# A change to a kernel

A Trainium2 kernel in raw Bass. Each change is traced through the code before it is run; then its result is given, and at the end why.

## The inputs

From the reference program:

~~~python
D_MODEL = 1024
BATCH = 1
SEQ = 256
DEPTH = 1
PLE_DIM = 256
N_DIFF_HEADS = 8
DIFF_HEAD_DIM = 64
DIFF_V_DIM = 2 * DIFF_HEAD_DIM
N_RET_HEADS = 4
RET_KEY_DIM = 128
RET_VAL_DIM = 2 * RET_KEY_DIM
D_FF = 4 * D_MODEL
Q_BLOCK = 128
RET_CHUNK = 128
EPS = 1e-6
DIFF_QK_W = N_DIFF_HEADS * 2 * DIFF_HEAD_DIM
DIFF_V_W = N_DIFF_HEADS * DIFF_V_DIM
RET_QK_W = N_RET_HEADS * RET_KEY_DIM
RET_V_W = N_RET_HEADS * RET_VAL_DIM
IN_SPLITS = (DIFF_QK_W, DIFF_QK_W, DIFF_V_W,
             RET_QK_W, RET_QK_W, RET_V_W, RET_V_W,
             D_MODEL, D_MODEL)
D_IN = sum(IN_SPLITS)
D_MIX = D_MODEL
MLA_HEADS = 8
MLA_NOPE = 64
MLA_ROPE = 32
MLA_V = 64
MLA_Q_RANK = 384
MLA_KV_RANK = 256
ROPE_BASE = 10000.0
MOBA_HEADS = 8
MOBA_HEAD_DIM = 64
MOBA_BLOCK = 256
MOBA_TOPK = 3
D_FF_2 = 2816
FFN_RES = 0.5
NEG_INF = -1e30
IN_SPLITS_2 = (MLA_Q_RANK, MLA_KV_RANK, MLA_ROPE,
             MOBA_HEADS * MOBA_HEAD_DIM, MOBA_HEADS * MOBA_HEAD_DIM, MOBA_HEADS * MOBA_HEAD_DIM)
def setup_inputs(seed=0):
    out = dict(first_inputs(seed))
    for name, value in second_inputs(seed + 1).items():
        if name != "x":
            out[name + "_2"] = value
    return out
def setup_inputs(seed=0):
    import zlib
    import numpy as np
    out = dict(_drawn_inputs(seed))
    spreads = {}
    factors = {'g_mix': 2.747,
     'lam_k1': 4.012,
     'lam_q2': 4.191,
     'g_diff_sub': 6.138,
     'g_ret_sub': 8.0,
     'g_mlp': 3.106,
     'g_ple': 200.0,
     'ffn1_norm_2': 6.52,
     'mix_norm_2': 6.453,
     'mla_q_norm_2': 8.0,
     'mla_kv_norm_2': 8.0,
     'ffn2_norm_2': 7.572,
     'final_norm_2': 20.45}
    for name, (base, spread) in spreads.items():
        noise = np.random.default_rng([zlib.crc32(name.encode()), seed]).standard_normal(out[name].shape)
        drawn = base * np.exp(spread * noise) if base else spread * noise
        out[name] = __import__('jax').numpy.asarray(drawn.astype(out[name].dtype))
    for name, factor in factors.items():
        out[name] = (out[name] * factor).astype(out[name].dtype)
    return out
~~~

## The kernel

This version passes the check below. Parts that the changes do not touch are left out, as marked.

~~~python
import math
from contextlib import ExitStack
import numpy as np
import concourse.bass as bass
from concourse import mybir
P = 128
D, TB, SEQ = 1024, 2, 256
KT = D // P
EPS = 1e-6
BIG = 1e30
RAW_SLOTS, HI_SLOTS = 6, 4
UNIT = 2048
HALF = 512
# ... lines 14 to 16 left out
DH, DHD = 8, 64
# ... lines 18 to 20 left out
IN_CB = 16
# ... lines 22 to 24 left out
MH, NOPE, ROPE, MV = 8, 64, 32, 64
QR, KVR = 384, 256
# ... lines 27 to 30 left out
U0, _n = {}, 0
for _name, _count in UNITS:
    U0[_name] = _n
# ... lines 34 to 38 left out
CB_IN2, CB_UQ, CB_UKV = IN_CB, IN_CB + len(IN2), IN_CB + len(IN2) + 2
# ... lines 40 to 46 left out
def unit_width(u):
# ... lines 48 to 51 left out
    if U0["uq"] <= u < U0["ukv"]:
        return 3 * QR
    return UNIT
def work_batches():
# ... lines 56 to 62 stand in the diff
            order += [("rv", k - 12)]
    order += [("ya", 0, 1)]
    order += [("ya", 1, h) for h in range(2)]
    order += [("yr", tb, h) for tb in range(TB) for h in range(2)]
    order += [("m", tb, h) for tb in range(TB) for h in range(2)]
    order += [("mlp", tb, h) for tb in range(TB) for h in range(2)]
    order += [("p",)]
# ... lines 70 to 76 stand in the diff
            order += [(kind + "v", j)]
    order += [("ffn2", tb, h) for tb in range(TB) for h in range(2)]
    return {name: n for n, name in enumerate(order)}
def score_maps():
    order = [("d", 0, 0), ("d", 0, 1)]
    for k in range(6, IN_CB):
        if k - 5 < DH:
            order += [("d", k - 5, 0), ("d", k - 5, 1)]
        if 11 <= k < 15:
            order += [("r", k - 11)]
    order += [("b", h) for h in range(BH)] + [("l", h) for h in range(MH)]
    return {name: n for n, name in enumerate(order)}
WB, SM = work_batches(), score_maps()
# ... lines 90 to 95 left out
SOFT = {("d", h, c): 2 * h + c for h in range(DH) for c in range(2)}
SOFT.update({("b", h): 2 * DH + h for h in range(BH)})
SOFT.update({("l", h): 2 * DH + BH + h for h in range(MH)})
SPLIT, LOW, _n, _m = {}, {}, 0, 0
for _name in WB:
    if _name[0] in COLUMN:
        SPLIT[_name], LOW[_name] = _n, _m
        _n, _m = _n + BLOCKS, _m + BLOCKS - 1
    elif _name[0] in ("p", "ya", "m", "ff", "f1", "f2", "cq", "ckv"):
        SPLIT[_name] = _n
# ... lines 106 to 112 stand in the diff
    return 2.0 ** (-8.0 * (h + 1) / 8)
def two_blocks(nc, x_d, p_d, g_mix, w_in, lam_q1, lam_k1, lam_q2, lam_k2, g_diff, g_ret, w_bd, w_br, w_out,
               g_mlp, w_ff1, w_ff2, g_ple, w_pg, w_pl, g_fin1, pos_d, g_ffn1, w_g1, w_u1, w_d1, g_mix2,
# ... lines 116 to 121 left out
    def sb(name, shape, dt=f32, where=None):
        size = (2 if dt == bf16 else 4) * int(np.prod(shape[1:]))
# ... lines 124 to 127 left out
        return nc.alloc_sbuf_tensor_at(name, shape, dt, offset=where)
# ... lines 129 to 176 left out
    L, aT0, aT1, bias0, bias1 = lay(named["hB_hi"], ("L", [P, 4, 384]), ("aT0", [P, 384]), ("aT1", [P, 384]),
                                    ("bias0", [P, 384]), ("bias1", [P, 384]))
    decay0, decay1 = lay(named["bias1"] + 4 * 384, ("decay0", [P, 384]), ("decay1", [P, 384]))
    aT, bias, decay, sT = [aT0, aT1], [bias0, bias1], [decay0, decay1], [sT0, sT1]
    fT0, fT1, act_r, act_f, pl_s, sg, pT0, pT1, p_sb, gain_mid, fE0, fE1 = lay(
# ... lines 182 to 188 left out
    (mq_tm, mk_tm, mv, mqT, mkT, cq, ckv, q_tm, k_tm, v_tm, qT, kT, pos_k, posdist, kr) = lay(
        arena, ("mq_tm", [P, TB, 512]), ("mk_tm", [P, TB, 512]), ("mv", [P, TB, 512]), ("mqT", [P, 4, SEQ]),
        ("mkT", [P, 4, SEQ]), ("cq", [P, TB, QR]), ("ckv", [P, TB, KVR + ROPE]),
        ("q_tm", [P, TB, MH, MQ]), ("k_tm", [P, TB, MH, MQ]), ("v_tm", [P, TB, MH, MV]),
        ("qT", [MQ, MH, SEQ]), ("kT", [MQ, MH, SEQ]), ("pos_k", [P, SEQ]), ("posdist", [P, 384]),
        ("kr", [P, TB, ROPE]))
# ... lines 195 to 204 left out
    bank = [ctx.enter_context(nc.psum_tensor(f"bank{i}", [P, HALF], f32)) for i in range(8)]
# ... lines 206 to 209 left out
    work = lambda name: bank[6 + WB[name] % 2]
# ... lines 211 to 213 left out
    def sem(name):
        sems[name] = ctx.enter_context(nc.semaphore(name))
        return sems[name]
# ... lines 217 to 222 left out
    lo_ready = sem("lo_ready")
# ... lines 224 to 236 left out
    work_done = sem("work_done")
    work_out = [sem("work_out0"), sem("work_out1")]
    split_hi = sem("split_hi")
    proj_done, proj_out = sem("proj_done"), sem("proj_out")
# ... lines 241 to 243 left out
    act_turned, turned_hi, turned_lo = sem("act_turned"), sem("turned_hi"), sem("turned_lo")
    up_done, act_ready, up_out = sem("up_done"), sem("act_ready"), sem("up_out")
# ... lines 246 to 252 stand in the diff
    yr_src = sem("yr_src")
    lam_prod, lam_exp = sem("lam_prod"), sem("lam_exp")
    pl_done, pl_out, pg_sig = sem("pl_done"), sem("pl_out"), sem("pg_sig")
    csq, c_src = sem("csq"), sem("c_src")
    pos_ready, ang_ready, trig_ready = sem("pos_ready"), sem("ang_ready"), sem("trig_ready")
    rot_ready, kr_ready = sem("rot_ready"), sem("kr_ready")
# ... lines 259 to 264 stand in the diff
    x_gain, mean_part, mean_ready, scaled = (sem(n) for n in ("x_gain", "mean_part", "mean_ready", "scaled"))
    out_done = sem("out_done")
    def unit_view(buf, n, cols):
        return buf[:, 0:n * cols].rearrange("p (t n) -> p t n", n=cols)
    block = ctx.enter_context(nc.Block())
    @block.sync
    def _(sp):
        def load(u, pieces, turns=0):
            if u >= RAW_SLOTS:
                sp.wait_ge(unit_used, u - RAW_SLOTS + 1 + 12 * turns)
            for dst, w in pieces:
                sp.dma_start(dst, w).then_inc(raw_in[u % RAW_SLOTS], 16)
        def narrow(u, w, kt0, n, c0, cols, turns=0):
# ... lines 278 to 306 left out
        for cb in range(IN_CB):
# ... lines 308 to 329 left out
        def gated(u, w_g, w_u, w_d):
# ... lines 331 to 333 left out
            def step(i, r=0, turns=0):
# ... lines 335 to 345 left out
        for n, (c0, cols) in enumerate(IN2):
# ... lines 347 to 380 left out
    def _(pe):
# ... lines 382 to 387 left out
        def products(outs, h, kt0, n, tb, u, cols, first, last, du=0, t0=0, operand=None):
            if u > 1:
                pe.wait_ge(lo_ready, u + 1 + du)
            for t in range(t0, n):
# ... lines 392 to 395 left out
                elif u < 2:
                    pe.wait_ge(lo_ready, u + 1)
# ... lines 398 to 402 left out
        def work_free(n, dw=0):
            if n >= 2:
                pe.wait_ge(work_out[n % 2], n // 2 + dw)
        def turn(name, blocks, dw=0):
            work_free(WB[name], dw)
            col = 0
            for blk in blocks:
                rows, cols = blk.shape[0], blk.shape[-1]
                mm = pe.transpose(work(name)[0:cols, col:col + rows], blk, ident)
                col += rows
            mm.then_inc(work_done, 1)
        def turned(name, dw=0):
            n = WB[name]
            pe.wait_ge(work_out[n % 2], n // 2 + 1 + dw)
# ... lines 417 to 421 left out
        def turn_rows(name, buf, tb, halves=range(2)):
            for h in halves:
# ... lines 424 to 429 left out
                turn((name, tb, h), [buf[:, tb, (4 * h + j) * P:(4 * h + j + 1) * P] for j in range(4)])
        def src_turn(name, tb):
            turn_rows(name, x if name in X_SUM else src, tb)
        def narrow_block(out, name, u, tb, cols, middle=None):
# ... lines 434 to 450 left out
        def apply_weights(name, a, v, cols):
            b = work(name)
            work_free(WB[name])
# ... lines 454 to 466 stand in the diff
                pe.wait_ge(qk_turned, len(BY_VEC))
            pe.wait_ge(score_out, SM["r", h] - 1)
# ... lines 469 to 472 left out
        def ret_out(h):
            pe.wait_ge(score_out, SM["r", h] + 1)
            pe.wait_ge(proj_out, copies(10))
            apply_weights(("rv", h), sT[h % 2], [vr[:, tb, h * RV:(h + 1) * RV] for tb in range(TB)], RV)
        def mix_turn(tb, half):
            pe.wait_ge(x_in[2 * tb + half], 16)
            turn(("mix", tb, half), [x[:, tb, (4 * half + j) * P:(4 * half + j + 1) * P] for j in range(4)])
        def gain_turn(n):
            pe.transpose(bank[4][:, 32 * n:32 * n + 32], g_rows[n][0:32, :], ident[0:32, 0:32]).then_inc(g_turned, 1)
        def first_products(t0, t1):
            out = proj(0, 0)[:, :]
            for t in range(t0, t1):
# ... lines 485 to 496 left out
                else:
                    pe.wait_ge(lo_ready, 1)
# ... lines 499 to 507 left out
        for cb in range(IN_CB):
            u = U0["in"] + 2 * cb
            if cb >= 2:
                pe.wait_ge(proj_out, copies(cb - 1))
            if cb == 0:
                sums = [[proj(0, tb)[:, :]] for tb in range(TB)]
                pe.wait_ge(x_in[0], 16)
                for n in range(BLOCKS):
                    mm = pe.transpose(first_bank(n), x[:, 0, n * P:(n + 1) * P], ident)
                    if n % 2:
                        mm.then_inc(work_done if n > 1 else first_turned, 1)
# ... lines 519 to 541 left out
                gain_turn(2)
            if cb == 5:
                pe.wait_ge(g_ready, 2)
# ... lines 545 to 551 stand in the diff
                    ret_scores(cb - 11)
                diff_out(cb - 6)
            if cb >= 12:
# ... lines 555 to 563 left out
        def square_product(name, h, u0, operand, before=None, steps=()):
            steps = dict(steps)
            for tb in range(TB):
                acc_free(name, tb)
                for j in range(4):
                    if j % 2 == 0 and operand not in COLUMN:
                        turned((operand, tb, j // 2))
# ... lines 571 to 582 left out
        pe.wait_ge(proj_out, copies(IN_CB))
# ... lines 584 to 589 left out
        def ff_up0(u0, norm):
            out = [up(0, 0)[:, :]]
            products(out, hA, 0, 4, 0, u0, HALF, True, False, operand=norm)
            turn_rows(norm, x, 1, (0,))
            products(out, hA, 4, 2, 0, u0 + 1, HALF, False, False, operand=norm)
# ... lines 595 to 604 stand in the diff
                    if j == 0 and i == 1:
                        acc_free(name, 1)
                    if j == 0 and i > 2:
                        pe.wait_ge(up_out, 2 * steps - 1 + tb + 2 * di)
# ... lines 609 to 615 left out
        turn(("p",), [p_sb[:, tb, k * P:(k + 1) * P] for k in range(2) for tb in range(TB)])
        def relu_up(i):
            u = U0["ff"] + (2 if i == 1 else 4 * (i - 1))
            for j in range(2):
                for tb in range(TB):
                    if j == 0 and i == 1:
                        acc_free("ff", 1)
                    if j == 0 and i > 2:
                        pe.wait_ge(up_out, 2 * (i - 1) + tb + 1)
# ... lines 625 to 628 left out
        def relu_down(i, tb, j):
            pe.wait_ge(f_ready, i + 1)
            if i == j == 0:
                acc_free("ff", tb)
                pe.wait_ge(up_out, 2 + 2 * tb)
# ... lines 634 to 644 left out
        pe.wait_ge(up_out, 2 * (last + 1))
# ... lines 646 to 652 left out
        for tb in range(TB):
# ... lines 654 to 664 left out
        def gated(name, norm, base):
            u, n = U0[name], FF2 // SUB
            ff_up0(u, norm)
            def down(v, i, tb, r=0, first=False, last=False):
                pe.wait_ge(turned_lo, TURNED[name] + i + 1 + 4 * r)
                return products([acc(tb, c)[:, :] for c in range(2)], fT, 2 * (i % 2), 2, tb, v, D, first, last,
                                12 * r)
            def step(i, r=0):
                v = u + 4 + 3 * (i - 2)
                ff_up(name, v, i, base + i, 12 * r, 4 * r)
                for tb in range(TB):
                    if i == 2:
                        acc_free(name, tb)
                        pe.wait_ge(up_out, 2 * base + 2 + 2 * tb)
# ... lines 679 to 692 left out
            else:
                pe.wait_ge(turned_lo, TURNED[name] + n)
                pe.wait_ge(lo_ready, v + 2)
# ... lines 696 to 705 left out
        def head_scores(kind, h):
            if kind == "b":
                half = slice(h % 2 * BD, h % 2 * BD + BD)
                scores(("b", h), mqT[half], mkT[half], h // 2)
            else:
                scores(("l", h), qT, kT, h)
        def pair(kind, j, beside, between=None):
            if between:
                between()
# ... lines 715 to 717 left out
            for h in (2 * j, 2 * j + 1):
                m = SOFT[kind, h]
                pe.wait_ge(a_ready, m - 2 * DH + 1)
                turn((kind + "a", h), [L[:, m % 4, b * P:(b + 1) * P] for b in range(3)])
            beside()
            name = (kind + "v", j)
            b = work(name)
            work_free(WB[name])
            for h in (2 * j, 2 * j + 1):
                turned((kind + "a", h))
                v = [mv[:, tb, h * BD:(h + 1) * BD] if kind == "b" else v_tm[:, tb, h, :] for tb in range(TB)]
                a, y = aT[h % 2], b[h % 2 * BD:(h % 2 + 1) * BD]
# ... lines 730 to 747 stand in the diff
                pe.wait_ge(proj_out, copies(cb - 1))
            if n == 0:
                pe.wait_ge(acc_out, 2 * ACC["f1"] + 1)
# ... lines 751 to 754 left out
            else:
                for j in range(2):
                    for tb in range(TB):
# ... lines 758 to 762 left out
                        if (n, j, tb) in between:
                            between[n, j, tb]()
        def queries(n):
            cb = CB_UQ + n
            pe.wait_ge(proj_out, copies(cb - 1))
            for tb in range(TB):
                turned(("cq", tb))
                mm = products([proj(cb, tb)[:, 0:QR]], cT, 0, 3, tb, U0["uq"] + n, QR, True, True)
                mm.then_inc(unit_used if tb else proj_done, 1)
        def keys_values(tb):
            pe.wait_ge(proj_out, copies(CB_UKV))
# ... lines 774 to 777 left out
        def turn_heads(buf, pairs=range(MH // 2)):
            for j in pairs:
                for n, (h, tb) in enumerate((h, tb) for h in (2 * j, 2 * j + 1) for tb in range(TB)):
                    mm = pe.transpose(bank[j][0:MQ, n * P:(n + 1) * P], buf[:, tb, h, :], ident)
                mm.then_inc(heads_done, 1)
        def turn_queries():
            pe.wait_ge(rot_ready, 2)
            pe.wait_ge(proj_out, copies(CB_UKV) + 2)
# ... lines 786 to 795 left out
        def output(n, tb, t0=0, t1=2):
            if n == 0:
                pe.wait_ge(proj_out, copies(CB_UKV) + 1 + tb)
            pe.wait_ge(cat_ready, n + 1)
            return products([acc(tb, c)[:, :] for c in range(2)], hA, 2 * O2_ROWS[n], t1, tb, U0["o2"] + n, D,
                            n == 0, n == 3 and t1 == 2, t0=t0)
        def output_step(n, tb):
# ... lines 803 to 810 stand in the diff
        queries(1)
        pe.wait_ge(proj_out, copies(CB_IN2 + 5))
# ... lines 813 to 833 left out
    def _(act):
# ... lines 835 to 844 left out
        def split(name, di=0):
            act.wait_ge(work_done, WB[name] + 1 + 2 * di)
            (dst, _), b = rows_of(name)
            if name[0] not in COLUMN:
                act.activation(dst, b, ACT.Copy).then_inc(split_hi, 1)
# ... lines 850 to 852 left out
            for n in range(BLOCKS):
                act.activation(dst[:, n, :], b[:, n, :], ACT.Copy, scale=g_col[:, c0 + n:c0 + n + 1]).then_inc(split_hi, 1)
# ... lines 855 to 878 left out
        def proj_copy(cb):
            dst = [(qk_tm[cb % 2], 0)] * 4 + [(va, 0), (va, HALF)] + [(qk_tm[cb % 2], 0)] * 2
# ... lines 881 to 883 left out
            buf, c0 = dst[cb]
            for tb in range(TB):
                proj_ready(cb, tb, U0["in"] + 2 * cb + 1)
                f = ACT.Sigmoid if cb > 12 else ACT.Copy
                act.activation(buf[:, tb, c0:c0 + HALF], proj(cb, tb)[:, :], f, scale=inv_rms("mix", tb))\
                   .then_inc(proj_out, 1)
# ... lines 890 to 895 left out
        def weights_copy(name, h):
            n = WB[name, h]
            act.wait_ge(work_done, n + 1)
            act.activation(aT[h % 2][:, :], work((name, h))[:, 0:384], ACT.Copy).then_inc(work_out[n % 2], 1)
        def diff_y(h):
            n = WB["v", h]
            act.wait_ge(work_done, n + 1)
# ... lines 903 to 905 left out
            y.then_inc(work_out[n % 2], 1)
        def ret_y(h):
            n = WB["rv", h]
            act.wait_ge(work_done, n + 1)
            act.activation(yr[:, :, h * RV:(h + 1) * RV], work(("rv", h))[:, :].rearrange("p (t n) -> p t n", n=RV),
                           ACT.Copy).then_inc(work_out[n % 2], 1)
# ... lines 912 to 921 left out
        def first_split(n):
# ... lines 923 to 925 left out
            else:
                act.wait_ge(work_done, 1)
# ... lines 928 to 940 left out
        hi(2)
        squares("mix", 0)
# ... lines 943 to 950 stand in the diff
                act.activation(ga[:, :, 0:HALF], ga[:, :, 0:HALF], ACT.Sigmoid).then_inc(gates_ready, 1)
            if k == IN_CB:
                split(("ya", 0, 0))
            if step >= 0:
                proj_copy(step)
            if k < IN_CB:
                hi(2 * k + 3)
            if 6 <= step < 14:
                diff_y(step - 6)
            if step >= 12:
                ret_y(step - 12)
            if k == IN_CB:
                split(("ya", 0, 1))
            if step == 5:
                act.wait_ge(lam_prod, 2)
                act.activation(lam_s[:, 2:4], lam_s[:, 0:2], ACT.Exp).then_inc(lam_exp, 1)
            if 5 <= step < 13:
                for c in range(2):
                    exps(SOFT["d", step - 5, c], SM["d", step - 5, c])
# ... lines 970 to 991 left out
        def step_ready(i, tb, last_unit, di=0, du=0):
            if tb == 0:
                act.wait_ge(up_done, i + 1 + di)
# ... lines 995 to 1009 left out
        for tb in range(TB):
# ... lines 1011 to 1062 left out
        def gated(name, norm, base):
            u, n = U0[name], FF2 // SUB
            def silu(i, tb, r=0):
                step_ready(base + i, tb, u + (1, 3)[i] if i < 2 else u + 3 * i - 1, 4 * r, 12 * r)
                act.activation(act_r[:, tb, 0:SUB], up(tb, i)[:, 0:SUB], ACT.Silu, scale=inv_rms(norm, tb))\
                   .then_inc(act_ready, 1)
            def turned_split(i, r=0):
                act.wait_ge(act_turned, TURNED[name] + i + 1 + 4 * r)
                act.activation(fT[0][:, 2 * (i % 2):2 * (i % 2) + 2, :], act_T[:, :, :], ACT.Copy).then_inc(turned_hi, 1)
# ... lines 1072 to 1075 left out
            turned_split(0)
            hi(u + 6)
            silu(1, 0)
            silu(1, 1)
            def step(i, r=0):
                v = u + 4 + 3 * (i - 2)
# ... lines 1082 to 1091 stand in the diff
                    step(i, r)
            hi(u + 33)
            act.wait_ge(unit_used, u + 31)
            turned_split(n - 1)
            hi(u + 34)
        gated("f1", "ffn1", DFF // HALF)
        def in2_copy(n):
            buf, cols = [(cq, QR), (ckv, KVR + ROPE), (mq_tm, 512), (mk_tm, 512), (mv, 512)][n]
            for tb in range(TB):
                proj_ready(CB_IN2 + n, tb, U0["in2"] + 2 * n + 1)
                act.activation(buf[:, tb, :], proj(CB_IN2 + n, tb)[:, 0:cols], ACT.Copy, scale=inv_rms("mix2", tb))\
                   .then_inc(proj_out, 1)
        def cat_split(n):
            b = WB[("l" if n < 2 else "b") + "v", 2 * (n % 2) + 1]
            for k in (b - 3, b):
                act.wait_ge(work_out[k % 2], k // 2 + 1)
            act.activation(hA[0][:, 2 * n:2 * n + 2, :], yT[:, 2 * n:2 * n + 2, :], ACT.Copy).then_inc(cat_hi, 1)
        def pair(kind, j, last):
            weights_copy(kind + "a", 2 * j)
            if not last:
                for h in (2 * j + 2, 2 * j + 3):
                    exps(SOFT[kind, h], SM[kind, h])
# ... lines 1114 to 1119 left out
        for n in range(1, 5):
# ... lines 1121 to 1126 left out
            if n == 2:
                act.wait_ge(proj_out, copies(CB_IN2 + 2))
# ... lines 1129 to 1142 left out
        def queries_copy():
            for tb in range(TB):
                proj_ready(CB_UQ, tb, U0["uq"])
                act.activation(q_tm[:, tb, 0:4, :], proj(CB_UQ, tb)[:, 0:QR].rearrange("p (h c) -> p h c", c=MQ), ACT.Copy,
                               scale=rsc[:, tb:tb + 1]).then_inc(proj_out, 1)
        def keys_values_copy(tb):
# ... lines 1149 to 1154 left out
            kv.then_inc(proj_out, 1)
# ... lines 1156 to 1170 left out
        for tb in range(TB):
# ... lines 1172 to 1215 left out
    def _(vec):
        chain = [0]
        def link(ins):
            chain[0] += 1
            ins.then_inc(vec_step, 1)
            vec.wait_ge(vec_step, chain[0])
        def lo(u, du=0):
            if u >= N_UNITS:
                return
            vec.wait_ge(hi_ready, u + 1 + du)
            w = unit_width(u)
            vec.tensor_tensor(w_lo[u % RAW_SLOTS][:, 0:w], raw[u % RAW_SLOTS][:, 0:w],
                              w_hi[u % HI_SLOTS][:, 0:w].bitcast(f32), ALU.subtract).then_inc(lo_ready, 1)
        def lo_half(u, n):
# ... lines 1230 to 1233 left out
            if n:
                t.then_inc(lo_ready, 1)
        def split(name, di=0):
# ... lines 1237 to 1240 left out
            vec.wait_ge(split_hi, SPLIT[name] + 1 + 2 * di)
            vec.tensor_tensor(dst, b, hi.bitcast(f32), ALU.subtract).then_inc(work_out[WB[name] % 2], 1)
        def low_blocks(name, blocks):
# ... lines 1244 to 1246 left out
            for n in blocks:
                vec.scalar_tensor_tensor(out=dst[:, n, :], in0=b[:, n, :], scalar=g_col[:, c0 + n:c0 + n + 1],
                                         in1=hi[:, n, :].bitcast(f32), op0=ALU.mult, op1=ALU.subtract)\
                   .then_inc(norm_lo if n < BLOCKS - 1 else work_out[WB[name] % 2], 1)
# ... lines 1251 to 1264 left out
        def logits(name, b, scale):
            m = SOFT[name]
            vec.wait_ge(score_done, SM[name] + 1)
            for tb, c in enumerate((slice(0, P), slice(P, 384))):
                t = vec.tensor_tensor_reduce(out=L[:, m % 4, c], in0=score(name)[:, c], in1=b[:, c], scale=-scale,
                                             scalar=3e38, op0=ALU.add, op1=ALU.min, accum_out=mn[:, m, tb:tb + 1])
            t.then_inc(score_out, 1)
        def qk_turn(cb, quarters):
            vec.wait_ge(proj_out, copies(cb + 1))
            dst, b0 = {0: (qaT, 0), 1: (qaT, 4), 2: (kaT, 0), 3: (kaT, 4), 6: (qrT, 0), 7: (krT, 0)}[cb]
            whole = qk_tm[cb % 2][:, :, :].rearrange("p t (b j f) -> p t b j f", j=4, f=32)
            there = dst[:, b0:b0 + 4, :].rearrange("p b (t a c) -> p t b a c", a=4, c=32)
            for a in quarters:
                for j in range(4):
                    t = vec.transpose(there[32 * j:32 * j + 32, :, :, a, :], whole[32 * a:32 * a + 32, :, :, j, :])
            if quarters[-1] == 3:
# ... lines 1281 to 1285 left out
        def combine(h):
            m = 2 * h
            vec.wait_ge(exp_ready, m + 2)
            link(vec.reciprocal(rsm[:, m:m + 2, :], sm[:, m:m + 2, :]))
            link(vec.scalar_tensor_tensor(out=qc[:, h, :], in0=rsm[:, m + 1, :], scalar=neglam[:, 0:1],
                                          in1=sm[:, m, :], op0=ALU.mult, op1=ALU.mult))
            for tb, c in enumerate((slice(0, P), slice(P, 384))):
# ... lines 1293 to 1299 stand in the diff
            for tb in range(TB):
                y = buf[:, tb, h * width:(h + 1) * width]
# ... lines 1302 to 1307 left out
        def first_piece(n):
# ... lines 1309 to 1313 left out
            vec.tensor_tensor(w_lo[u][:, cols], raw[u][:, cols], w_hi[u][:, cols].bitcast(f32), ALU.subtract)\
               .then_inc(lo_ready if n in (3, 5) else first_lo, 1)
# ... lines 1316 to 1320 left out
        def first_low(n):
            vec.wait_ge(split_hi, n + 2)
            for k in (n, n + 1):
                vec.scalar_tensor_tensor(out=hA[1][:, k, 0:P], in0=first_bank(k), scalar=g_col[:, k:k + 1],
                                         in1=hA[0][:, k, 0:P].bitcast(f32), op0=ALU.mult, op1=ALU.subtract)\
                   .then_inc(norm_lo if k < BLOCKS - 1 else work_out[0], 1)
# ... lines 1327 to 1339 left out
        for k in range(IN_CB):
            step = k - 1
# ... lines 1342 to 1351 left out
            if step < 4 and step in BY_VEC:
                qk_turn(step, range(2))
            if 5 <= step < 13:
                diff_logits(step - 5)
            if 11 <= step < 15:
                h = step - 11
# ... lines 1358 to 1361 left out
            if k - 1 in POOL_LOW:
                vec.wait_ge(lo_ready, 2 * k + 3)
            lo(2 * k + 3)
            if step < 4 and step in BY_VEC:
                qk_turn(step, range(2, 4))
            if 6 <= step < 14:
                head_squares("v", step - 6, src, P, DH, ssy, ysq, vjunk)
            if step >= 12:
                head_squares("rv", step - 12, yr, RV, RH, ssr, rsq, rjunk)
            if step == 5:
                vec.wait_ge(lam_exp, 1)
                link(vec.tensor_tensor(lam_s[:, 0:1], lam_s[:, 3:4], lam_s[:, 2:3], ALU.subtract))
# ... lines 1374 to 1379 stand in the diff
                vec.wait_ge(ystd, 1)
                vec.wait_ge(gd_in, 16)
                for n in range(2 * TB):
                    y = src[:, n // 2, n % 2 * HALF:(n % 2 + 1) * HALF].rearrange("p (h c) -> p h c", c=P)
                    r = rsy[:, n * DH // 2:(n + 1) * DH // 2]
                    link(vec.tensor_tensor(y, y, r.unsqueeze(2).to_broadcast([P, DH // 2, P]), ALU.mult))
# ... lines 1386 to 1389 left out
            if k not in POOL_LOW:
# ... lines 1391 to 1398 left out
        for tb in range(TB):
            y = yr[:, tb, :].rearrange("p (h c) -> p h c", c=RV)
            r = rsr[:, tb * RH:(tb + 1) * RH]
            link(vec.tensor_tensor(y, y, r.unsqueeze(2).to_broadcast([P, RH, RV]), ALU.mult))
# ... lines 1403 to 1409 left out
        vec.wait_ge(proj_out, copies(IN_CB))
# ... lines 1411 to 1442 left out
        def square(i, tb, r=0):
            vec.wait_ge(act_ready, 2 * i + tb + 1 + 6 * r)
            vec.scalar_tensor_tensor(out=act_f[:, tb, :], in0=up(tb, i)[:, :], scalar=0.0, in1=act_r[:, tb, :],
                                     op0=ALU.max, op1=ALU.mult).then_inc(up_out, 1)
# ... lines 1447 to 1450 left out
        def relu_turn(i):
            vec.wait_ge(up_out, 2 * i + 2)
            whole = act_f[:, :, :].rearrange("p t (k j f) -> p t k j f", j=4, f=32)
            there = relu_T[:, :, :].rearrange("p k (t a c) -> p t k a c", a=4, c=32)
# ... lines 1455 to 1458 left out
        def relu_low(i):
            vec.wait_ge(f_hi, i + 1)
            hi, dst = (t[:, :, :] for t in (fT, fE)[i % 2])
            vec.tensor_tensor(dst, relu_T[:, :, :], hi.bitcast(f32), ALU.subtract).then_inc(f_ready, 1)
        relu_turn(0)
        relu_low(0)
        vec.wait_ge(lo_ready, U0["ff"] + 6)
        lo(U0["ff"] + 6)
        for tb in range(TB):
            square(1, tb)
        relu_turn(1)
        for i in range(2, DFF // HALF):
# ... lines 1471 to 1478 left out
            if i == 2:
                vec.wait_ge(lo_ready, v + 5)
# ... lines 1481 to 1504 left out
        def mid_norm(tb):
# ... lines 1506 to 1508 left out
            vec.wait_ge(work_done, WB["ffn1", tb, 1] + 1)
# ... lines 1510 to 1521 left out
        def gated(name, norm_in, base, norm_out):
            u, n = U0[name], FF2 // SUB
            def multiply(i, tb, r=0):
                n = SQ[norm_in, tb]
                vec.wait_ge(act_ready, 2 * (base + i) + tb + 1 + 8 * r)
                vec.scalar_tensor_tensor(out=act_f[:, tb, 0:SUB], in0=up(tb, i)[:, SUB:2 * SUB], scalar=rs[:, n:n + 1],
                                         in1=act_r[:, tb, 0:SUB], op0=ALU.mult, op1=ALU.mult).then_inc(up_out, 1)
            def turn_act(i, r=0):
                vec.wait_ge(up_out, 2 * (base + i) + 2 + 8 * r)
                whole = act_f[:, :, 0:SUB].rearrange("p t (k j f) -> p t k j f", j=4, f=32)
                there = act_T[:, :, :].rearrange("p k (t a c) -> p t k a c", a=4, c=32)
                for a in range(4):
                    for j in range(4):
                        t = vec.transpose(there[32 * j:32 * j + 32, :, :, a, :], whole[32 * a:32 * a + 32, :, :, j, :])
                t.then_inc(act_turned, 1)
            def turned_low(i, r=0):
                vec.wait_ge(turned_hi, TURNED[name] + i + 1 + 4 * r)
                hi, dst = (t[:, 2 * (i % 2):2 * (i % 2) + 2, :] for t in fT)
                vec.tensor_tensor(dst, act_T[:, :, :], hi.bitcast(f32), ALU.subtract).then_inc(turned_lo, 1)
# ... lines 1541 to 1544 left out
            turned_low(0)
            vec.wait_ge(lo_ready, u + 6)
# ... lines 1547 to 1549 left out
            def step(i, r=0):
                v = u + 4 + 3 * (i - 2)
                turn_act(i - 1, r)
# ... lines 1553 to 1564 stand in the diff
                    step(i, r)
            turn_act(n - 1)
            turned_low(n - 1)
# ... lines 1568 to 1652 left out
        def normalize(kind, h):
# ... lines 1654 to 1656 left out
            for tb, c in enumerate((slice(0, P), slice(P, 384))):
                t = vec.tensor_scalar(L[:, m % 4, c], L[:, m % 4, c], rsm[:, m, tb:tb + 1], None, ALU.mult)
# ... lines 1659 to 1662 left out
        def pair_y(kind, j):
            n = WB[kind + "v", j]
            vec.wait_ge(work_done, n + 1)
            vec.tensor_copy(yT[:, j + (4 if kind == "b" else 0), :], work((kind + "v", j))[:, 0:SEQ])\
               .then_inc(work_out[n % 2], 1)
# ... lines 1668 to 1671 left out
        def pair(kind, j, last):
            if not last:
                next_pair(kind, j + 1)
            n = WB[kind + "a", 2 * j + 1]
            vec.wait_ge(work_done, n + 1)
            vec.tensor_copy(aT[1][:, :], work((kind + "a", 2 * j + 1))[:, 0:384]).then_inc(work_out[n % 2], 1)
        def heads_copy(first, buf, pairs=(0, 2)):
            for j in pairs:
# ... lines 1680 to 1691 stand in the diff
        trig_pairs()
        lo(U0["in2"] + 5)
        vec.wait_ge(csq, 4)
        vec.wait_ge(gain_in, GAIN["c"])
        for tb in range(TB):
            for n, (buf, c0, cols) in enumerate(((cq, 0, QR), (ckv, QR, KVR))):
                vec.tensor_tensor(buf[:, tb, 0:cols], buf[:, tb, 0:cols], gain[:, c0:c0 + cols], ALU.mult)\
                   .then_inc(c_src, 1)
        lo(U0["in2"] + 6)
# ... lines 1701 to 1716 stand in the diff
        normalize_pair("b", 0)
        vec.wait_ge(cstd, 1)
        vec.wait_ge(proj_out, copies(CB_UQ + 1))
        for tb in range(TB):
            if tb == 0:
                vec.wait_ge(proj_done, CB_UQ + 2)
            else:
                vec.wait_ge(unit_used, U0["uq"] + 2)
            vec.tensor_scalar(q_tm[:, tb, 4:8, :], proj(CB_UQ + 1, tb)[:, 0:QR].rearrange("p (h c) -> p h c", c=MQ),
                              rsc[:, tb:tb + 1], None, ALU.mult).then_inc(proj_out, 1)
# ... lines 1727 to 1775 left out
    def _(pool):
        chain = [0]
        def link(ins):
            chain[0] += 1
            ins.then_inc(pool_step, 1)
            pool.wait_ge(pool_step, chain[0])
# ... lines 1782 to 1795 left out
        def low(u):
            pool.wait_ge(hi_ready, u + 1)
            pool.wait_ge(lo_ready, u)
            w = unit_width(u)
            pool.tensor_tensor(w_lo[u % RAW_SLOTS][:, 0:w], raw[u % RAW_SLOTS][:, 0:w],
                               w_hi[u % HI_SLOTS][:, 0:w].bitcast(f32), ALU.subtract).then_inc(lo_ready, 1)
        def head_bias(k, base, slope, scale):
            pool.tensor_scalar(bias[k % 2][:, :], base, slope / scale, 1.0, ALU.mult, ALU.mult).then_inc(bias_ready, 1)
        pool.memset(nhalf[:, :], -0.5).then_inc(nhalf_ready, 1)
        pool.wait_ge(nhalf_ready, 1)
        def gain_rows(n, *rows):
            for k, g in enumerate(rows):
# ... lines 1808 to 1819 left out
        for k in POOL_LOW[:4]:
            low(2 * k + 4)
        pool.wait_ge(mask_in, 16)
        for h in range(DH):
# ... lines 1824 to 1831 stand in the diff
        pool.wait_ge(ysq, TB * DH)
        inverse_rms(ssy[:, :], msy[:, :], rsy[:, :], P).then_inc(ystd, 1)
# ... lines 1834 to 1841 left out
        for n in (5, 7, 8):
            low(U0["ff"] + n)
# ... lines 1844 to 1846 left out
        for tb in range(TB):
# ... lines 1848 to 1851 left out
        for tb in range(TB):
# ... lines 1853 to 1857 left out
            link(inverse_rms(ss[:, n:n + 1], ms[:, n:n + 1], rs[:, n:n + 1], D))
            pool.tensor_tensor(rs[:, n:n + 1], rs[:, n:n + 1], rs[:, m:m + 1], ALU.mult).then_inc(rstd_ready, 1)
        for n in (5, 7):
            low(U0["f1"] + n)
# ... lines 1862 to 1864 left out
        def block_bias(h):
            if h >= 2:
                pool.wait_ge(score_out, SM["b", h - 2] + 1)
# ... lines 1868 to 1877 stand in the diff
        pool.wait_ge(kr_ready, 1)
        for n in range(2):
            four = slice(n * MH // 2, (n + 1) * MH // 2)
            q_rot = q_tm[:, :, four, NOPE:MQ]
            pool.wait_ge(proj_out, copies(CB_UQ + n + 1))
            rotate(pool, link, q_rot, q_rot, rot_t[:, :, four, :], heads(cos2), heads(sin2)).then_inc(rot_ready, 1)
# ... lines 1884 to 1888 left out
        for n in (5, 7):
            low(U0["f2"] + n)
# ... lines 1891 to 1934 left out
~~~

## The check

Each version is built for the chip and then run in the instruction-level simulator with its race detector on. The run must end, and the outputs must be finite and agree with the reference within bounds. A version can fail by a data race, a semaphore race, a deadlock, NaN or inf, wrong values, a read of memory that it has not written, or a refusal by the build. The simulator fills memory that was never written with NaN and refuses most reads of bytes that still belong to an earlier tile.

## Change 1, to the kernel above

~~~diff
--- before.py
+++ after.py
@@ -56,7 +56,7 @@
     order = [("mix", 0, 0), ("mix", 1, 0), ("mix", 0, 1), ("mix", 1, 1)]
     for k in range(IN_CB):
         if 6 <= k < 14:
-            order += [("a", k - 6), ("v", k - 6)]
+            order += [("v", k - 6)]
         if k == IN_CB - 1:
             order += [("ya", 0, 0)]
         if 12 <= k:
@@ -70,7 +70,7 @@
     order += [("ple", tb, h) for tb in range(TB) for h in range(2)]
     order += [("ffn1", tb, h) for tb in range(TB) for h in range(2)]
     order += [("mix2", tb, h) for tb in range(TB) for h in range(2)]
-    order += [("mq", tb) for tb in range(TB)] + [("cq", 0), ("cq", 1), ("ckv",)] + [("mk", tb) for tb in range(TB)]
+    order += [("cq", 0), ("cq", 1), ("ckv",)]
     for kind in "bl":
         for j in range(BH // 2):
             order += [(kind + "a", 2 * j), (kind + "a", 2 * j + 1)]
@@ -106,7 +106,7 @@
         _n += 1
 TURNED = {"f1": 0, "f2": FF2 // SUB}
 BY_VEC = (0, 1, 2, 3, 6, 7)
-POOL_LOW = (1, 2, 3, 4, 6, 7)
+POOL_LOW = (1, 2, 3, 4, 6, 7, 8, 9, 10, 11, 12, 13)
 def copies(cb):
     return 2 * cb
 def alibi(h):
@@ -246,7 +246,6 @@
     score_done, score_out = sem("score_done"), sem("score_out")
     bias_ready = sem("bias_ready")
     exp_ready = sem("exp_ready")
-    comb_ready = sem("comb_ready")
     ysq, rsq = sem("ysq"), sem("rsq")
     ystd, rstd_r, cstd = sem("ystd"), sem("rstd_r"), sem("cstd")
     gates_ready = sem("gates_ready")
@@ -259,6 +258,8 @@
     heads_done = sem("heads_done")
     heads_out = [sem("heads_out0"), sem("heads_out1")]
     k_full = sem("k_full")
+    a_turned = sem("a_turned")
+    m_turned = sem("m_turned")
     a_ready, cat_hi, cat_ready = sem("a_ready"), sem("cat_hi"), sem("cat_ready")
     vec_step, pool_step = sem("vec_step"), sem("pool_step")
     last_half, half_added, half_squared = sem("last_half"), sem("half_added"), sem("half_squared")
@@ -454,13 +455,9 @@
             pe.matmul(b[:, 0:cols], a[:, 0:P], v[0], start=True, stop=True)
             pe.matmul(b[:, cols:2 * cols], a[:, P:2 * P], v[0], start=True, stop=False)
             pe.matmul(b[:, cols:2 * cols], a[:, 2 * P:384], v[1], start=False, stop=True).then_inc(work_done, 1)
-        def diff_turn(h):
-            pe.wait_ge(comb_ready, h + 1)
-            w = L[:, SOFT["d", h, 1] % 4, :]
-            turn(("a", h), [w[:, j * P:(j + 1) * P] for j in range(3)])
         def diff_out(h):
             pe.wait_ge(proj_out, copies(6))
-            turned(("a", h))
+            pe.wait_ge(a_turned, h + 1)
             apply_weights(("v", h), aT[h % 2], [va[:, tb, h * P:(h + 1) * P] for tb in range(TB)], P)
         def ret_scores(h):
             if h == 0:
@@ -545,7 +542,6 @@
                 pe.wait_ge(qk_turned, 4)
                 diff_scores(0)
             if 6 <= cb < 14:
-                diff_turn(cb - 6)
                 if cb < 13:
                     diff_scores(cb - 5)
                 else:
@@ -595,10 +591,6 @@
             turn_rows(norm, x, 1, (1,))
             products(out, hA, 4, 4, 0, u0 + 1, HALF, False, True, t0=2, operand=norm).then_inc(up_done, 1)
             narrow_block(up(1, 0)[:, :], norm, u0, 1, HALF)
-        def ff_turn(name, i, done, cols, di=0, blocks=range(TB)):
-            for tb in blocks:
-                pe.wait_ge(up_out, done - 1 + tb + 2 * di)
-                turn((name, i, tb), [act_f[:, tb, j * P:(j + 1) * P] for j in range(cols // P)], di)
         def ff_up(name, u, i, steps, du=0, di=0):
             for j in range(2):
                 for tb in range(TB):
@@ -730,18 +722,13 @@
                 pe.matmul(y[:, 0:SEQ], v[0], a[:, 0:SEQ], start=True, stop=False, skip_group_check=True)
                 mm = pe.matmul(y[:, P:SEQ], v[1], a[:, SEQ:384], start=False, stop=True, skip_group_check=True)
             mm.then_inc(work_done, 1)
-        def heads_turn(name, buf, n):
-            pe.wait_ge(proj_out, copies(CB_IN2 + n + 1))
-            for tb in range(TB):
-                turn((name, tb), [buf[:, tb, b * P:(b + 1) * P] for b in range(4)])
         def cq_turn():
             pe.wait_ge(c_src, 4)
             for tb in range(TB):
                 turn(("cq", tb), [cq[:, tb, k * P:(k + 1) * P] for k in range(3)])
         def ckv_turn():
             turn(("ckv",), [ckv[:, tb, k * P:(k + 1) * P] for k in range(2) for tb in range(TB)])
-        between = {(3, 1, 1): lambda: heads_turn("mq", mq_tm, 2), (4, 0, 0): cq_turn, (4, 0, 1): ckv_turn,
-                   (4, 1, 0): lambda: heads_turn("mk", mk_tm, 3)}
+        between = {(4, 0, 0): cq_turn, (4, 0, 1): ckv_turn}
         for n, (_, cols) in enumerate(IN2):
             cb, u = CB_IN2 + n, U0["in2"] + 2 * n
             if n >= 2:
@@ -803,8 +790,7 @@
             mm = output(n, tb)
             if tb:
                 mm.then_inc(unit_used, 1)
-        for tb in range(TB):
-            turned(("mk", tb))
+        pe.wait_ge(m_turned, 2)
         for h in range(2):
             head_scores("b", h)
         queries(0)
@@ -943,8 +929,6 @@
         squares("mix", 1)
         for k in range(IN_CB + 1):
             step = k - 1
-            if 6 <= step < 14:
-                weights_copy("a", step - 6)
             if k == 14:
                 act.wait_ge(proj_out, copies(13))
                 act.activation(gr[:, :, :], gr[:, :, :], ACT.Silu).then_inc(gates_ready, 1)
@@ -1082,10 +1066,15 @@
                 if i > 2:
                     hi(v + 2, r)
                 hi(v + 3, r)
-                turned_split(i - 1, r)
+                if i > 2:
+                    turned_split(i - 1, r)
                 hi(v + 4, r)
+                if i == 2:
+                    act.wait_ge(up_out, 2 * base + 4)
                 for tb in range(TB):
                     silu(i, tb, r)
+                if i == 2:
+                    turned_split(1)
             step(2)
             with act.Fori(0, 2) as r:
                 for i in range(3, 7):
@@ -1293,7 +1282,16 @@
                 t = vec.scalar_tensor_tensor(out=L[:, (m + 1) % 4, c], in0=L[:, (m + 1) % 4, c],
                                              scalar=qc[:, h, tb:tb + 1], in1=L[:, m % 4, c],
                                              op0=ALU.mult, op1=ALU.add)
-            t.then_inc(comb_ready, 1)
+            link(t)
+        def weights_turn(h):
+            if h >= 2:
+                vec.wait_ge(work_done, WB["v", h - 2] + 1)
+            whole = L[:, (2 * h + 1) % 4, :].rearrange("p (b j f) -> p b j f", j=4, f=32)
+            there = aT[h % 2][:, :].rearrange("p (b a c) -> p b a c", a=4, c=32)
+            for a in range(4):
+                for j in range(4):
+                    t = vec.transpose(there[32 * j:32 * j + 32, :, a, :], whole[32 * a:32 * a + 32, :, j, :])
+            t.then_inc(a_turned, 1)
         def head_squares(name, h, buf, width, heads, sums, counter, scratch):
             n = WB[name, h]
             vec.wait_ge(work_out[n % 2], n // 2 + 1)
@@ -1374,6 +1372,7 @@
                 link(vec.tensor_scalar(neglam[:, :], lam_s[:, 0:1], -LAM_INIT, None, ALU.add))
             if 5 <= step < 13:
                 combine(step - 5)
+                weights_turn(step - 5)
             if 7 <= k < 11:
                 qk_turn(6 + (k - 7) // 2, range(k % 2 * -2 + 2, k % 2 * -2 + 4))
             if k == 15:
@@ -1553,12 +1552,15 @@
                 if i > 2:
                     lo(v + 2, 12 * r)
                     lo(v + 3, 12 * r)
-                turned_low(i - 1, r)
-                if i == 2:
-                    vec.wait_ge(lo_ready, v + 4)
-                lo(v + 4, 12 * r)
+                if i > 2:
+                    turned_low(i - 1, r)
+                    lo(v + 4, 12 * r)
                 for tb in range(TB):
                     multiply(i, tb, r)
+                if i == 2:
+                    turned_low(1)
+                    vec.wait_ge(lo_ready, v + 4)
+                    lo(v + 4)
             step(2)
             with vec.Fori(0, 2) as r:
                 for i in range(3, 7):
@@ -1680,12 +1682,15 @@
                 vec.wait_ge(heads_done, first + j + 1)
                 vec.tensor_copy(buf[:, 2 * j:2 * j + 2, :], bank[j][0:MQ, :].rearrange("p (h t) -> p h t", t=SEQ))\
                    .then_inc(heads_out[0], 1)
-        def turned_copy(name, dst):
-            n = WB[name]
-            vec.wait_ge(work_done, n + 1)
-            rows = dst.shape[0]
-            vec.tensor_copy(dst, work(name)[0:rows, :].rearrange("p (b t) -> p b t", t=dst.shape[-1]))\
-               .then_inc(work_out[n % 2], 1)
+        def heads_turn(n, buf, dst, quarters=range(4)):
+            vec.wait_ge(proj_out, copies(CB_IN2 + n + 1))
+            whole = buf[:, :, :].rearrange("p t (b j f) -> p t b j f", j=4, f=32)
+            there = dst[:, :, :].rearrange("p b (t a c) -> p t b a c", a=4, c=32)
+            for a in quarters:
+                for j in range(4):
+                    t = vec.transpose(there[32 * j:32 * j + 32, :, :, a, :], whole[32 * a:32 * a + 32, :, :, j, :])
+            if quarters[-1] == 3:
+                t.then_inc(m_turned, 1)
         lo(U0["in2"] + 3)
         positions()
         lo(U0["in2"] + 4)
@@ -1701,16 +1706,14 @@
         rotate(vec, link, ckv[:, :, KVR:KVR + ROPE], kr[:, :, :], rope_t[:, :, :], cos2[:, :, :], sin2[:, :, :])\
             .then_inc(kr_ready, 1)
         lo(U0["in2"] + 7)
-        lo(U0["in2"] + 8)
-        for tb in range(TB):
-            turned_copy(("mq", tb), mqT[:, :, tb * P:(tb + 1) * P])
-        lo(U0["in2"] + 9)
+        heads_turn(2, mq_tm, mqT)
+        heads_turn(3, mk_tm, mkT, range(2))
         split(("cq", 0))
         split(("cq", 1))
+        heads_turn(3, mk_tm, mkT, range(2, 4))
         split(("ckv",))
+        vec.wait_ge(lo_ready, U0["uq"])
         lo(U0["uq"])
-        for tb in range(TB):
-            turned_copy(("mk", tb), mkT[:, :, tb * P:(tb + 1) * P])
         lo(U0["uq"] + 1)
         next_pair("b", 0)
         lo(U0["ukv"])
@@ -1824,8 +1827,9 @@
             if h >= 2:
                 pool.wait_ge(score_out, SM["d", h - 2, 1] + 1)
             head_bias(h, negdist, alibi(h), DHD ** -0.5)
-            if h in (1, 2):
+            if h > 0:
                 low(2 * (5 + h) + 4)
+        low(2 * 13 + 4)
         for h in (2, 3):
             pool.wait_ge(score_out, SM["r", h - 2] + 1)
             pool.dma_start(decay[h % 2][:, :], decay_d[h]).then_inc(decay_in[h % 2], 16)
@@ -1868,10 +1872,12 @@
             head_bias(DH + h, posdist[:, :], alibi(h), BD ** -0.5)
         for h in range(2):
             block_bias(h)
+        low(U0["in2"] + 8)
         pool.wait_ge(csq, 4)
         for n, cols in enumerate((QR, KVR)):
             r = inverse_rms(ssc[:, 2 * n:2 * n + 2], msc[:, 2 * n:2 * n + 2], rsc[:, 2 * n:2 * n + 2], cols)
         r.then_inc(cstd, 1)
+        low(U0["in2"] + 9)
         for h in range(2, 4):
             block_bias(h)
         heads = lambda t: t[:, :, :].unsqueeze(2).to_broadcast([P, TB, MH // 2, ROPE])
~~~

### Trace

1. The hunks, in order.
- `work_batches`: drops `("a", h)`, `("mq", tb)`, `("mk", tb)`; renumbers `WB`, so banks 6/7 and `work_out` counts shift.
- `POOL_LOW` gains 8 to 13.
- Semaphores: `comb_ready` out; `a_turned`, `m_turned` in.
- PE: `diff_turn`, `ff_turn`, `heads_turn` removed; `diff_out` waits `a_turned`; `m_turned >= 2` replaces `turned(("mk", tb))`.
- ACT: `weights_copy("a", ...)` removed; in `gated` step 2, `turned_split(1)` moves behind `silu`, with a new wait on `up_out`.
- DVE: `combine` ends in `link`; new `weights_turn` (`L` to `aT`); gated step 2 reordered; new `heads_turn` (`mqT`, `mkT`); `lo` of in2+8, in2+9 removed.
- POOL: `low` for the even units 16 to 30, in2+8, in2+9.

2. New `WB`. Mix is 0 to 3; `v0..v5` are 4..9; k=12 gives v6=10, rv0=11; k=13 gives v7=12, rv1=13; rv2=14; `("ya",0,0)`=15; rv3=16. Twelve batches go, an even number, but v0 to v6 now alternate banks. `work_free(n)` waits `work_out[n%2] >= n//2`; each batch has one increment, for v and rv from `diff_y` or `ret_y`. The counts stay consistent.

3. Does `weights_turn(h)` read `L` after it is written? It reads slot `(2h+1)%4`; `combine` writes both column ranges and `link(t)` waits on the last. Slots are 1, 3, 1, ..., 3 for h=0..7. The next writer of slot 1 after h=0 is `logits` for m=5 on the same engine two steps later, with `link` waits of `combine(1)` in between. Shapes: `whole` is [32, 3, 32] per call, as is `there`; block (a, j) goes to (j, a), a full 128×128 transpose per b. Both operands are SBUF, the form `qk_turn` uses.

4. Is `aT[h%2]` free when rewritten? h=2 waits `work_done >= WB["v",0]+1 = 5`, incremented by the last matmul of `apply_weights`; the Trainium skill (TensorE: Matmul & The Clock Gate) states matmuls complete in program order. h=7 waits `WB["v",5]+1 = 10`. PE reads after `a_turned >= h+1`, one increment per h. For h=0, 1: `aT` lies over `hB_hi`; the removed copy waited only on the PE turn of `L`, and `L` in the same region is written by DVE earlier. Other users of that region are left out.

5. Removed PE waits. `diff_turn(h)` waited `comb_ready >= h+1` before `diff_scores(h+1)`. Did that guard the score bank? `ret_scores` carries its own `score_out >= SM - 1` wait; the body of `scores`/`diff_scores` is left out. At cb=13, `ret_scores(2)` waits `score_out >= SM["r",2]-1`. The order is d0(0,1), d1..d5 (2..11), d6 (12,13), r0=14, d7 (15,16), r1=17, r2=18; it needs 17, given by logits d7 at DVE k=13. That needs `score_done` of d7, issued at cb=12. No cycle arises.

6. `lo_ready` order. POOL `low(u)` waits `lo_ready >= u`, so all earlier units are counted. DVE at k waits `lo_ready >= 2k+3` when `k-1 in POOL_LOW`, then does `lo(2k+3)`. POOL units are 2k+4: h=1 gives 16 (k=6), h=2 18, h=3 20 (k=8), h=7 28 (k=12), then 30 (k=13). That equals `POOL_LOW` entries 6..13, and `POOL_LOW[:4]` is unchanged. DVE skips them under `if k not in POOL_LOW`. At k=9 it waits 21, met by unit 20; at k=14 it waits 31, met by unit 30. Every count has one possible source.

7. Cycle through POOL? `low(20)` follows `head_bias(3)`, which waits for logits d1 (DVE k=7); it needs unit 19 (DVE k=8). DVE at k=9 first runs `diff_logits(3)`, needing bias 3, already issued, then waits 21. `low(28)` follows bias 7 (logits d5, k=11) and needs unit 27 (k=12). `low(30)` needs unit 29 at k=13, which waits 29 from `low(28)`. The decay DMA for h=2 now follows `low(30)`; it already waited `SM["r",0]+1`, given at k=12, and is used at step 13 (k=14). POOL reaches it after DVE k=13, so it is not blocked. ACT `hi(2k+3)` timing is unchanged, and in this loop ACT lost only `weights_copy("a", ...)`.

8. `weights_turn(h)` at DVE k=h+6 waits on v(h-2), issued at PE cb=h+4, needing `a_turned >= h-1` from k=h+4. All arrows point backwards.

9. ACT gated step 2. Is `act_r` overwritten by `silu(2)` while `multiply(1)` reads it? Before, `turned_split(1)` ordered this. The new wait `up_out >= 2*base+4` is the increment of `multiply(1,1)`: `turn_act(1)` waits the same `2*(base+1)+2`. That closes it. `turned_split(1)` writes `fT[0][:, 2:4]`; its last readers are from the previous layer. It waits `act_turned`, given by `turn_act(1)` at the head of DVE step 2.

10. DVE gated step 2. `multiply(2)` writes `act_f` after `turn_act(1)` read it. The removed `turned_low(1)` wait used to separate them; now only program order on DVE does, with a wait on `act_ready` in between. The Trainium skill (PSUM — Partial Sum Buffer) calls the VectorE queue strict FIFO, and its warning on the VectorE page concerns read-after-write; this is write-after-read on one engine. `act_T` is next written by `turn_act(2)` after `turned_low(1)`, which waits `turned_hi`, so ACT's read has ended.

11. Deadlock in step 2? `lo(v+4)` now follows `multiply(2)`. `silu(2)` needs `unit_used` of `u+5`; `ff_up` at v=u+4 uses units u+4, u+5, with lows done earlier. PE next waits `up_out`, and `turned_lo >= TURNED+2` for `down(1)`; these come from `multiply` and `turned_low(1)`, neither needing a later PE step. `hi(v+4)` = `hi(u+8)` precedes `silu(2)` and needs slot u+4 released; before, `multiply(2)` followed `lo(u+8)`, which needed the same, so that release precedes the `up_out` wait.

12. `heads_turn`. It waits `proj_out >= copies(CB_IN2+n+1)`, covering both `in2_copy` halves. Increments: one for mq, one at mk quarters 2..3; `range(2)[-1]` is 1, no increment. PE waits 2. `heads_turn(3)` needs units in2+6, +7, both lowered before it. `mqT`, `mkT` were DVE-written before; they are now written once `proj_out` passes in2 blocks 2 and 3, the same waits PE made before the removed turns.

13. Units in2+8, +9 on POOL. `low(in2+8)` needs DVE `lo(in2+7)`, which follows `vec.wait_ge(csq, 4)` and `rotate`, not `cstd`; `csq` is incremented by neither printed POOL line. `low(in2+9)` follows and feeds PE n=4, j=1; `split(("cq",0))` needs `cq_turn` at (4,0,0), needing only in2+8. IN2 has five blocks, so `U0["uq"]` = in2+10, and the new `lo_ready >= U0["uq"]` wait orders `lo(uq)` after POOL's last increment. Width comes from `unit_width`, SBUF operands only.

14. Weighing. No printed line gives a certain fault. The possible ones, in order: an unseen reliance of `diff_scores` on the removed `comb_ready` wait, then the `act_f` write-after-read. The riskiest new access is `weights_turn` rewriting `aT[h%2]`, closed by `vec.wait_ge(work_done, WB["v", h - 2] + 1)` and `pe.wait_ge(a_turned, h + 1)`. The version is expected to pass.

Verdict before the run: it passes the check (chance of passing: 66 in 100).

### Result

The version failed with a data race.

~~~text
RaceCondition: Single-core race (core 0)
WRITE(act_f_127) without proper synchronization with prior op READ(act_f_127) which is DVE instruction #765, but this WRITE is only synchronized with DVE instructions through #764.
Prior Instruction I-7967 : DVE StreamTranspose wait:S[up_out]>=20 out=[dt.float32@act_T_136_set:[[512, 32], [128, 2], [256, 2], [1, 32]]] in=[dt.float32@act_f_127_set:[[1024, 32], [512, 2], [128, 2], [1, 32]]] 
Current Instruction I-7984 : DVE TensorScalarPtr wait:S[act_ready]>=21 out=[dt.float32@act_f_127_set:[[1024, 128], [1, 256]]] in=[dt.float32@bank4_set+256:[[512, 128], [1, 256]], dt.float32@rs_50_set+7:[[16, 128], [1, 1]], dt.float32@act_r_126_set:[[1024, 128], [1, 256]]] op0=AluOpType.mult reverse0=False op1=AluOpType.mult reverse1=False apply_transpose=False is_tensor_scalar_addr=False is_scalar_tensor_tensor=True is_tensor_tensor_scan=False negate_second_output=False  update:S[up_out]++1
~~~

## Trying a fix

The prior read, I-7967 with `up_out >= 20`, is the last transpose of `turn_act(1)` out of `act_f`; the write, I-7984 with `act_ready >= 21`, is `multiply(2, 0)`, since `2 * (8 + 2) + 0 + 1` is 21. Step 10 names this pair but trusts queue order. The change moved `turned_low(1)`, whose `turned_hi` wait proved through ACT that the transpose had finished, behind the write. Nothing else waits on instruction #765. A repair needs a wait on `act_turned >= TURNED[name] + 2`, that transpose's own increment, before `multiply`; this keeps the new order. The same move opens `act_T`: `turned_low(1)` now reads it after `multiply(2, 1)`, so the `up_out` wait of `turn_act(2)` no longer covers that read. A wait on `turned_lo >= TURNED[name] + 2` covers it.

~~~diff
--- before.py
+++ after.py
@@ -1556,4 +1556,6 @@
                     turned_low(i - 1, r)
                     lo(v + 4, 12 * r)
+                if i == 2:
+                    vec.wait_ge(act_turned, TURNED[name] + 2)
                 for tb in range(TB):
                     multiply(i, tb, r)
@@ -1562,4 +1564,5 @@
                     vec.wait_ge(lo_ready, v + 4)
                     lo(v + 4)
+                    vec.wait_ge(turned_lo, TURNED[name] + 2)
             step(2)
             with vec.Fori(0, 2) as r:
~~~

Both waits count increments that DVE has already issued, so neither can deadlock. `TURNED[name] + 2` is the count that ACT and PE already use for block 1, in f1 and in f2, and step 2 runs outside the loop with `r` at 0. The first wait closes the `act_f` race, the second the `act_T` race before `turn_act(2)`. What remains is a fault in the later code that the run never reached, such as `heads_turn` or the POOL lows. A pass is likely. Chance of passing: 82 in 100.

The patched version passed the check.

The run confirms the repair; it was not run on a chip. The waits cure the faults and keep the change's order. `multiply(2, 0)` now waits for the transposes, and `turn_act(2)` for `turned_low(1)`. The `act_T` wait was not tested alone. "the last transpose" is false: I-7967 carries the `up_out` wait, so it is the first; the last increments `act_turned`. "Nothing else waits" is false: `turned_split(1)` waits, after `silu(2)`.

## Why change 1 failed

The message supplies the rule: the detector does not take DVE program order as enough for a write after a read, so a chain of semaphores or an explicit drain has to cover the reader. In the passing kernel `turned_split(1)` stood before `silu(2)` and `turned_low(1)` before `multiply(2)`, and each path ran through `act_turned`. ACT's new wait `up_out >= 2 * base + 4` reaches only `multiply(1, 1)`, which comes before the transposes. The same rule applies to `act_T`, read by `turned_low(1)` and rewritten by `turn_act(2)`.

The Trainium skill (VectorE: DVE Perf Modes) reports stale data for a read after a write on one engine, describes a drain between ops, and notes that an op that is not held starts earlier. Whether this write after a read would do harm on a chip is left open here.

The trace in hindsight. Step 10 found the pair and the lost wait, then dismissed it: "this is write-after-read on one engine." It took a FIFO queue for completion order. It cited the `act_ready` wait without following it back: `silu(2)` now precedes `turned_split(1)`, so that chain ends before the transposes. `act_turned` was there for that reader, and no wait for its block-1 count stood before the write on either path.

The same step cleared `act_T` for ACT's read alone. DVE's own read in `turned_low(1)` was followed by `turn_act(2)` with no wait on `turned_lo`. That is the same kind of race by the code, though the failing run stopped before it; the patched version orders both pairs.

Step 14 ranked the removed `comb_ready` wait first and the `act_f` pair second; the patched version lacks the `comb_ready` wait too and passed. Its sentence "No printed line gives a certain fault" is false under this check: the printed lines of DVE and ACT step 2 hold the unordered pair.

To carry over. When a reorder moves a wait from between a DVE read and a later DVE write of the same buffer, follow each remaining wait back to the instruction that increments it and confirm that the chain covers the reader. The race detector flagged such a pair despite program order on the engine.
